# A change to a kernel

A Trainium2 kernel in raw Bass. Each change is traced through the code before it is run; then its result is given, and at the end why.

## The inputs

From the reference program:

~~~python
D_MODEL = 1024
BATCH = 1
SEQ = 512
DEPTH = 1
D_MIX = 1024
POOL_WINDOWS = (2, 4, 8, 16)
POOL_WIDTH = 512
POOL_GROUP = POOL_WIDTH // len(POOL_WINDOWS)
N_HEADS = 8
N_KV_HEADS = 2
HEAD_DIM = 64
ATTN_WIDTH = N_HEADS * HEAD_DIM
KV_WIDTH = N_KV_HEADS * HEAD_DIM
N_IDX_HEADS = 8
IDX_DIM = 64
TOPK_MAX = 256
ROPE_THETA = 10000.0
Q_BLOCK = 128
EPS = 1e-6
SPLITS = (POOL_WIDTH, POOL_WIDTH, ATTN_WIDTH, KV_WIDTH, KV_WIDTH, ATTN_WIDTH,
          N_IDX_HEADS * IDX_DIM, IDX_DIM, N_IDX_HEADS)
D_IN_PROJ = 2888
PLE_DIM = 256
MLA_HEADS = 8
QK_NOPE_DIM = 64
QK_ROPE_DIM = 32
V_HEAD_DIM = 64
Q_LORA_RANK = 384
KV_LORA_RANK = 256
CONV_CHANNELS = 512
CONV_WIDTH = 31
MLA_WIDTH = MLA_HEADS * V_HEAD_DIM
D_MIX_2 = MLA_WIDTH + CONV_CHANNELS
IN_PROJ_DIM = Q_LORA_RANK + KV_LORA_RANK + QK_ROPE_DIM + 2 * CONV_CHANNELS
D_FF = 2816
FFN_CONV_WIDTH = 3
NORM_EPS = 1e-6
_drawn_inputs = setup_inputs
def setup_inputs(seed=0):
    out = dict(first_inputs(seed))
    for name, value in second_inputs(seed + 1).items():
        if name != "x":
            out[name + "_2"] = value
    return out
def setup_inputs(seed=0):
    import zlib
    import numpy as np
    out = dict(_drawn_inputs(seed))
    spreads = {}
    factors = {'b_ada': 4.308,
     'q_norm_w': 6.878,
     'k_norm_w': 7.204,
     'g_q_a_2': 6.939,
     'g_kv_a_2': 3.761,
     'conv_b_2': 32.814,
     'conv_ln_b_2': 55.007,
     'ffn_dw_b_2': 8.0,
     'g_ple_2': 3.846,
     'conv_ln_g_2': 8.0,
     'g_ffn_post_2': 2.74}
    for name, (base, spread) in spreads.items():
        noise = np.random.default_rng([zlib.crc32(name.encode()), seed]).standard_normal(out[name].shape)
        drawn = base * np.exp(spread * noise) if base else spread * noise
        out[name] = __import__('jax').numpy.asarray(drawn.astype(out[name].dtype))
    for name, factor in factors.items():
        out[name] = (out[name] * factor).astype(out[name].dtype)
    return out
~~~

## The kernel

This version passes the check below. Parts that the changes do not touch are left out, as marked.

~~~python
from contextlib import ExitStack
import concourse.bass as bass
import numpy as np
from concourse import mybir
ALU = mybir.AluOpType
ACT = mybir.ActivationFunctionType
F32 = mybir.dt.float32
F32R = mybir.dt.float32r
I32 = mybir.dt.int32
P = 128
T = 512
NT = T // P
D = 1024
KD = D // P
EPS = 1e-6
NEG = -1e30
TAKEN = -3e38
HD = 64
TOPK = min(256, T // 4)
FF = 2816
NJ = FF // P
CW = 31
# ... lines 23 to 28 stand in the diff
SOFF = {3: 0, 2: 512, 0: 896, 1: 1024}
TOFF = {0: 0, 1: 512, 3: 896, 2: 1024}
QB = (("n", 0), ("n", 1), ("r", 0), ("n", 2), ("n", 3), ("r", 1))
INV2PI = float(np.float32(1 / (2 * np.pi)))
ROUND = 1.5 * 2 ** 23
_c1 = 6.28125
TWOPI = (_c1, float(np.uint32(np.float32(2 * np.pi - _c1).view(np.uint32) & 0xFFFFF000).view(np.float32)))
TWOPI = TWOPI + (float(np.float32(2 * np.pi - TWOPI[0] - TWOPI[1])),)
PI32 = float(np.nextafter(np.float32(np.pi), np.float32(0)))
U0, GP0, Q0, K0, V0, GA0, QI0, KI0, WI0, E1 = 0, 512, 1024, 1536, 1664, 1792, 2304, 2816, 2880, 2888
C_ID, C_R64, C_R32, C_TRI, C_HS, C_ONE, C_FREQ, C_RC, C_COS, C_SIN, C_END = (
    0, 128, 256, 384, 896, 898, 900, 901, 917, 1429, 1941)
VECS = [("c", 8), ("norm_w", 8), ("b_ada", 24), ("pool_scale", 4), ("g_mix_pre_2", 8), ("g_mix_post_2", 8),
        ("g_ffn_pre_2", 8), ("g_ffn_post_2", 8), ("ffn_dw_b_2", 22), ("conv_b_2", 4), ("conv_ln_g_2", 4),
        ("conv_ln_b_2", 4), ("g_q_a_2", 3), ("g_kv_a_2", 2), ("q_norm_w", 1), ("k_norm_w", 1),
        ("ffn_dw_w_2", 66), ("conv_w_2", 124)]
NV = sum(n for _, n in VECS)
def stream():
    def cols(c0, c1):
        return np.arange(c0, c1)
    out = [("ada", [("w_ada", k * P, (k + 2) * P, np.concatenate([cols(c, c + 512), cols(D + c, D + c + 512)]))])
# ... lines 50 to 63 left out
    for c in range(2):
        heads = np.arange(4 * c, 4 * c + 4)[:, None] * 96
        w("w_q_b_2", (0, 384), np.concatenate([(heads + np.arange(HD)).ravel(), (heads + np.arange(HD, 96)).ravel()]))
    heads = np.arange(8)[:, None] * P
    w("w_kv_b_2", (0, 256), np.concatenate([(heads + np.arange(HD)).ravel(), (heads + np.arange(HD, P)).ravel()]))
# ... lines 69 to 79 left out
def constants():
    c = np.zeros((P, C_END), np.float32)
    c[:, C_ID:C_ID + P] = np.eye(P)
# ... lines 83 to 88 left out
    q, k = np.arange(P)[:, None], np.arange(P)[None, :]
    c[:, C_TRI + 384:C_TRI + 512] = np.where(k <= q, 0.0, NEG)
# ... lines 91 to 93 left out
    half = 16
    inv = (10000.0 ** (-np.arange(0, 32, 2, dtype=np.float32) / np.float32(32))).astype(np.float32)
    c[:, C_FREQ] = inv[np.arange(P) % half]
    c[:, C_RC:C_RC + 16] = 1.0 / np.arange(1, 17)
    freqs = (10000.0 ** (-np.arange(32, dtype=np.float32) / np.float32(32))).astype(np.float32)
    ang = (np.arange(T, dtype=np.float32)[None, :] * freqs[np.arange(P) % 32][:, None]).astype(np.float32)
    c[:, C_COS:C_COS + T] = np.cos(ang.astype(np.float64))
    c[:, C_SIN:C_SIN + T] = np.sin(ang.astype(np.float64))
    return c
def build(nc, a, out):
    ctx = ExitStack()
    with ctx:
        def sb(name, shape, dt=F32):
            return ctx.enter_context(nc.sbuf_tensor(name, shape, dt))
        def sem(name):
            return ctx.enter_context(nc.semaphore(name))
        spot = [(nc.sbuf_base + 63) // 64 * 64]
        def place(name, shape, dt=F32, at=None):
            size = int(np.prod(shape[1:])) * 4
# ... lines 113 to 117 left out
        wlo, _ = place("wlo", [P, RAWS, 2048], F32R, raw_at)
        whi, _ = place("whi", [P, HIS, 2048], F32R)
        R, _ = place("R", [P, KD, T])
        Bh, bh_at = place("Bh", [P, 8, T], F32R)
        Bl, bl_at = place("Bl", [P, 8, T], F32R)
        Bhf, _ = place("Bhf", [P, 8 * T], F32, bh_at)
        Blf, _ = place("Blf", [P, 8 * T], F32, bl_at)
        A, a_at = place("A", [P, 44 * T])
        Ar, _ = place("Ar", [P, 44 * T], F32R, a_at)
        M, _ = place("M", [P, 4 * T + 16])
        con, _ = place("con", [P, C_END])
        wpt, _ = place("wpt", [P, 4, P])
        vec, _ = place("vec", [P, NV])
        small, _ = place("small", [P, 400])
        nrm, _ = place("nrm", [P, 4, 40])
        assert spot[0] <= nc.sbuf_usable_end
        ps = ctx.enter_context(nc.psum_tensor("ps", [P, 8, 512], F32))
        def av(tile, n=1, w=T, of=A):
            lo = int(tile * T)
            return of[:, lo:lo + n * w].rearrange("p (n w) -> p n w", n=n)
        def ar(tile, n):
            return av(tile, n, of=Ar)
        ident = con[:, C_ID:C_ID + P]
        ones = con[:, C_ONE:C_ONE + 1]
        cosT, sinT = con[:, C_COS:C_COS + T], con[:, C_SIN:C_SIN + T]
        tri = con[:, C_TRI + 384:C_TRI + 512]
        rot64, rot32 = con[:, C_R64:C_R64 + P], con[:, C_R32:C_R32 + P]
# ... lines 145 to 148 left out
        def col(name, i=0, n=1):
            return vec[:, vat[name] + i:vat[name] + i + n]
# ... lines 151 to 165 left out
        qiT, kid, kiw, sc = av(0, 4), av(4)[:, 0], av(5)[:, 0], av(6, 4)
        qT, kdup, vtok, gat = av(10, 4), av(14, 2), av(16)[:, 0], av(17, 4)
# ... lines 168 to 172 left out
        pp = [A[:, 37 * T:37 * T + T + CP], A[:, 38 * T + CP:39 * T + 2 * CP]]
        acc = A[:, 40 * T:44 * T]
        gacc = M[:, 0:2 * T]
        t1, t2, rl = av(40)[:, 0], av(41)[:, 0], av(42, 2)
        kbx = av(43, 1)[:, 0].rearrange("p (t w) -> p t w", t=NT)
        vT, sqk = M[:, 2 * T:3 * T], M[:, 3 * T:4 * T]
        sqx = [vT, sqk]
        p1 = [A[:, 1280 * i:1280 * (i + 1)] for i in range(2)]
# ... lines 181 to 183 left out
        cpad = A[:, 0:4 * (T + CP)].rearrange("p (n w) -> p n w", n=4)
        cacc = av(4.25, 4)
        gt2, qa, kva = av(8.25, 2), av(10.25, 3), av(13.25, 2)
        qnh, qnl, kvh, kvl = ar(15.25, 3), ar(18.25, 3), ar(21.25, 2), ar(23.25, 2)
        qno, qro, kno, kro = av(25.25, 4), av(29.25, 2), av(31.25, 4), av(35.25)[:, 0]
        v2 = av(36.25, 4)
        s2a, s2b, s2c = av(40.25)[:, 0], av(41.25)[:, 0], av(42.25)[:, 0]
        sq2 = [s2a, s2b]
        p2 = [A[:, int(8.25 * T) + 1280 * i:int(8.25 * T) + 1280 * (i + 1)] for i in range(2)]
        pT2 = [A[:, int(13.25 * T) + 1280 * i:int(13.25 * T) + 1280 * (i + 1)] for i in range(2)]
# ... lines 194 to 199 stand in the diff
        up = M[:, 3 * T + 16:4 * T + 16]
        rBf = sinT
        fo = Bhf[:, :].rearrange("p (n w) -> p n w", n=8)
        etok, htok, otok = av(0, 4, D), av(8, 4, D), av(32, 4, D)
        h3h, h3l = ar(16, 8), ar(24, 8)
        pTf = Blf[:, 0:2 * T].rearrange("p (k n) -> p k n", k=2)
        pTh, pTl = Bl[:, 2:4, :], Bl[:, 4:6, :]
        grow = Blf[:, 6 * T:8 * T]
# ... lines 208 to 212 left out
        wchunk = [i for i, c in enumerate(chunks) if c[0] == "w"]
        wnum = {ci: w for w, ci in enumerate(wchunk)}
# ... lines 215 to 217 left out
        plan = ([("kiw", "A")] + [("qi", "A")] * 4 + [("k", "A"), ("vT", "A")] + [("q", "A")] * 4
# ... lines 219 to 222 left out
        aplan = ([("n0", "A"), ("mod", "D"), ("mod", "D"), ("kirot", "D"), ("wiT", "D")] + [("qirot", "D")] * 4
                 + [("idx", "A")] * 24 + [("gmod", "D"), ("krot", "D")] + [("qrot", "D")] * 4
                 + [("kb", "D"), ("vtok", "A")] + [("pool", "D")] * 4
                 + [("n2", "A"), ("krrot", "D"), ("n3", "D"), ("n4", "D")] + [("q2rot", "D")] * 2
                 + [("lnm", "D"), ("lnv", "D"), ("n6", "D"), ("n7", "A"), ("n8", "D")])
        def takers(order):
            first, done, count = {}, [], {"A": 0, "D": 0}
            for i, (name, e) in enumerate(order):
# ... lines 231 to 237 left out
        chunk_end = [int(x) for x in np.cumsum(per_chunk)]
        s_raw = [sem(f"s_raw{i}") for i in range(RAWS)]
        s_hi = sem("s_hi")
        s_lo = sem("s_lo")
        s_half = sem("s_half")
        s_blk = sem("s_blk")
        s_ev = {"A": sem("s_evA"), "D": sem("s_evD")}
        s_aux = sem("s_aux")
        s_aev = {"A": sem("s_aevA"), "D": sem("s_aevD")}
        s_con, s_trig, s_vec, s_wp = sem("s_con"), sem("s_trig"), sem("s_vec"), sem("s_wp")
        s_x = [sem(f"s_x{i}") for i in range(4)]
        s_pos, s_p, s_grow, s_out = sem("s_pos"), sem("s_p"), sem("s_grow"), sem("s_out")
        dch, ach, pch = sem("dve_chain"), sem("act_chain"), sem("pool_chain")
        s_csil = sem("s_csil")
        s_v, s_rt, s_rs = sem("s_v"), sem("s_rt"), sem("s_rs")
        s_sq, s_cs = sem("s_sq"), sem("s_cs")
        s_mod = sem("s_mod")
        s_xr = sem("s_xr")
        s_hh, s_hl = sem("s_hh"), sem("s_hl")
        s_ki, s_kid, s_qi = sem("s_ki"), sem("s_kid"), sem("s_qi")
        s_idx = sem("s_idx")
        s_kd, s_qr = sem("s_kd"), sem("s_qr")
        s_pool, s_pld = sem("s_pool"), sem("s_pld")
        s_qk, s_msk, s_nb, s_exp = sem("s_qk"), sem("s_msk"), sem("s_nb"), sem("s_exp")
        s_pn, s_pt, s_pc, s_pv = sem("s_pn"), sem("s_pt"), sem("s_pc"), sem("s_pv")
# ... lines 263 to 268 stand in the diff
        s_pTh, s_pTl, s_h3, s_ot = sem("s_pTh"), sem("s_pTl"), sem("s_h3"), sem("s_ot")
        def bank(name, i):
            return (first[name] + i) % 4
        def took(eng, name, i):
            e, v = done_at[first[name] + i]
            eng.wait_ge(s_ev[e], v)
        def abank(name, i=0):
            return 5 + (afirst[name] + i) % 3
        def atook(eng, name, i=0):
            e, v = adone_at[afirst[name] + i]
            eng.wait_ge(s_aev[e], v)
# ... lines 280 to 290 left out
        def obank(pair):
            return 3 if pair % 2 == 0 else 7
        block = ctx.enter_context(nc.Block())
        @block.sync
        def _(sp):
            sp.dma_start(vec[:, :], a["vecs"]).then_inc(s_vec, 16)
            for i in range(4):
                sp.dma_start(R[:, 2 * i:2 * i + 2, :], a["xT"][2 * i:2 * i + 2].rearrange("k p t -> p k t")) \
                    .then_inc(s_x[i], 16)
                if i == 0:
                    sp.dma_start(con[:, 0:C_COS], a["con"][:, 0:C_COS]).then_inc(s_con, 16)
            for ci, (kind, src, k, n) in enumerate(chunks):
                if ci == 10:
                    sp.dma_start(con[:, C_COS:C_END], a["con"][:, C_COS:C_END]).then_inc(s_trig, 16)
# ... lines 305 to 309 left out
                sp.dma_start(raw[:, ci % RAWS, 0:k * n], src).then_inc(s_raw[ci % RAWS], 16)
# ... lines 311 to 319 left out
        def _(g):
            pc = [0]
            def link(ins):
                pc[0] += 1
                ins.then_inc(pch, 1)
                g.wait_ge(pch, pc[0])
# ... lines 326 to 329 left out
            for i in range(2):
                ins = g.memset(pp[i][:, 0:CP], 0.0)
                link(ins)
            for grp in range(4):
                took(g, "u", grp)
                if grp:
                    g.wait_ge(s_pld, grp)
                link(g.tensor_copy(pp[0][:, CP:CP + 1], uT[:, grp, 0:1]))
                for step in range(grp + 1):
                    d = 1 << step
                    src, dst = pp[(step + 1) % 2], pp[step % 2]
                    if step == 0:
                        ins = g.tensor_tensor(dst[:, CP + 1:CP + T], uT[:, grp, 1:T], uT[:, grp, 0:T - 1], ALU.add)
                    else:
                        ins = g.tensor_tensor(dst[:, CP:CP + T], src[:, CP:CP + T], src[:, CP - d:CP - d + T], ALU.add)
# ... lines 345 to 357 stand in the diff
        @block.scalar
        def _(act):
            f = nc.scalar.activation
            ac, hw, sqn, rt = [0], [0], [0], [0]
            def link(ins):
                ac[0] += 1
                ins.then_inc(ach, 1)
                act.wait_ge(ach, ac[0])
            def hi(n=1):
                for _ in range(n):
# ... lines 368 to 375 left out
            def square(tile, src, signal=None, depth=1):
                if sqn[0] >= depth:
                    act.wait_ge(s_cs, sqn[0] - depth + 1)
                sqn[0] += 1
                return f(tile, src, ACT.Square).then_inc(signal or s_sq, 1)
# ... lines 381 to 386 left out
            f(csil, col("c", 0, 8), ACT.Silu).then_inc(s_csil, 1)
# ... lines 388 to 409 left out
            src = filled(act, "k", 0)
            link(f(kraw, src, ACT.Copy, scale=col("k_norm_w")))
            square(sqk, src, evA, depth=1)
            f(vT, filled(act, "vT", 0), ACT.Copy).then_inc(evA, 1)
            for n in range(24):
                w = (n // 8 + 2) * P
                src = afilled(act, "idx", n)
                if n >= 2:
                    act.wait_ge(s_idx, n - 1)
                f(rl[:, n % 2, 0:w], src[:, 0:w], ACT.Relu, scale=HD ** -0.5).then_inc(s_aev["A"], 1)
# ... lines 420 to 422 left out
            for i in range(4):
                src = filled(act, "q", i)
                link(f(qT[:, i, :], src, ACT.Copy, scale=col("q_norm_w")))
                square(gat[:, i, :], src, evA, 99)
                if i % 2:
                    hi(1)
            for i in range(2):
                if i == 0:
                    act.wait_ge(s_cs, 11)
# ... lines 432 to 437 left out
            atook(act, "kb")
# ... lines 439 to 441 left out
            f(vtok, afilled(act, "vtok"), ACT.Copy).then_inc(s_aev["A"], 1)
# ... lines 443 to 451 left out
            for i in range(4):
                atook(act, "pool", i)
                f(pmh[:, i, :], uT[:, i, :], ACT.Copy).then_inc(s_mh, 1)
            def attention(base, scale_of, p, pT, out_pair):
                def evac(h):
                    for b, wd in enumerate((512, 512, 256)):
                        act.wait_ge(s_pt, base * 24 + 3 * h + b + 1)
                        if b == 0 and h >= 2:
                            act.wait_ge(s_pv, base * 8 + h - 1)
                        f(pT[h % 2][:, 512 * b:512 * b + wd], ps[:, b, 0:wd], ACT.Copy).then_inc(s_pc, 1)
                for h in range(8):
                    act.wait_ge(s_nb, base * 8 + h + 1)
                    for qt in QORD:
                        o, w = SOFF[qt], (qt + 1) * P
                        f(p[h % 2][:, o:o + w], p[h % 2][:, o:o + w], ACT.Exp, bias=nb[:, h % 2, qt:qt + 1],
                          scale=scale_of(h, qt), accum_out=sm[:, h % 2, qt:qt + 1]).then_inc(s_exp, 1)
                    if h:
                        evac(h - 1)
                    if h >= 3 and h % 2:
                        out_pair(h // 2 - 1)
                evac(7)
                out_pair(3)
            def out1(pair):
                act.wait_ge(s_ao, pair + 1)
                f(aoh[:, pair, :], ao, ACT.Copy).then_inc(s_mh, 1)
            attention(0, lambda h, qt: rqs[:, qt, h:h + 1], p1, pT1, out1)
            for k in range(KD):
                took(act, "y", k)
                f(Bh[:, k, :], R[:, k, :], ACT.Copy, scale=col("g_mix_pre_2", k)).then_inc(s_hh, 1)
                square(sqy[k % 2], R[:, k, :], depth=2)
                if k % 2:
                    hi(1)
            root()
            f(rB, afilled(act, "n2"), ACT.Copy).then_inc(s_aev["A"], 1)
            for j in range(4):
                took(act, "in2", 4 * (j // 2) + j % 2)
                f(gt2[:, j % 2, :], gt2[:, j % 2, :], ACT.Sigmoid).then_inc(s_sg, 1)
# ... lines 489 to 496 stand in the diff
                square(sq2[i % 2], qa[:, i, :], depth=2)
            hi(1)
            took(act, "in2", 10)
            square(sq2[0], qa[:, 2, :], depth=2)
            took(act, "in2", 11)
            square(sq2[1], kva[:, 0, :], depth=2)
            hi(1)
            took(act, "in2", 12)
# ... lines 505 to 507 left out
            for i in range(3):
                act.wait_ge(s_qn, i + 1) if i < 2 else atook(act, "n3")
                f(qnh[:, i, :], qa[:, i, :], ACT.Copy).then_inc(s_hh, 1)
            for i in range(2):
                act.wait_ge(s_qn, 3) if i < 1 else atook(act, "n4")
# ... lines 513 to 517 left out
            for i, (what, n) in enumerate(QB):
# ... lines 519 to 526 left out
            def out2(pair):
                act.wait_ge(s_pv, 8 + 2 * pair + 2)
                f(Bh[:, pair, :], ps[:, obank(pair), :], ACT.Copy).then_inc(s_mh, 1)
            attention(1, lambda h, qt: SCALE2, p2, pT2, out2)
            for j in range(4):
                act.wait_ge(s_ln, j + 1) if j < 3 else atook(act, "lnm")
                square(sq2[j % 2], cacc[:, j, :], depth=2)
            root()
            for j in range(4):
                act.wait_ge(s_ln2, j + 1) if j < 3 else atook(act, "lnv")
                link(f(cacc[:, j, :], cacc[:, j, :], ACT.Silu, scale=col("conv_ln_g_2", j),
                       bias=col("conv_ln_b_2", j)))
                f(Bh[:, 4 + j, :], cacc[:, j, :], ACT.Copy).then_inc(s_mh, 1)
# ... lines 540 to 545 left out
            for k in range(KD):
                act.wait_ge(s_h2, k + 1)
                f(Bh[:, k, :], R[:, k, :], ACT.Copy, scale=col("g_ffn_pre_2", k)).then_inc(s_hh, 1)
# ... lines 549 to 567 left out
            for i in range(8):
                t, hf = i // 2, i % 2
                src = filled(act, "e", i)
                link(f(etok[:, t, 512 * hf:512 * hf + 512], src, ACT.Copy))
                ins = f(cosT, src, ACT.Square, accum_out=sse[:, t, hf:hf + 1])
# ... lines 573 to 579 left out
            for i in range(16):
                c, t = i // 4, i % 4
                src = filled(act, "plg", i) if i < 4 else filled(act, "plh", i - 4)
                f(otok[:, t, c * 256:(c + 1) * 256], src[:, 0:256], ACT.Sigmoid).then_inc(evA, 1)
# ... lines 584 to 587 left out
        def _(pe):
# ... lines 589 to 610 left out
            def weights(w, sel):
# ... lines 612 to 615 left out
                lo = wlo[:, ci % RAWS, 0:k * n].rearrange("p (k n) -> p k n", k=k)
# ... lines 617 to 640 left out
            def sum_sq(tile, k, n, free=None, via=None):
# ... lines 642 to 648 left out
                sums(tile, k, n).then_inc(s_cs, 1)
# ... lines 650 to 682 left out
            def turn(name, i, rot, src, of):
                took(pe, *of)
                mm(abegin(name, i), rot, src, start=True, stop=True).then_inc(s_aux, 1)
# ... lines 686 to 692 left out
            for n in range(24):
                qt, h = n // 8 + 1, n % 8
# ... lines 695 to 706 left out
            head_sums(0, sqk, ("k", 0)).then_inc(s_cs, 1)
            for i in range(3):
                head_sums(1 + i, gat[:, i, :], ("q", i)).then_inc(s_cs, 1)
            chunk([("ga", 0), ("ga", 1)])
            head_sums(4, gat[:, 3, :], ("q", 3)).then_inc(s_cs, 1)
# ... lines 712 to 742 left out
            def attention(base, scores, values, p, pT, pair_free):
                def qk(h):
                    for n, qt in enumerate(QORD):
                        b = (4, 5, 5, 6)[n]
                        if h and n != 2:
                            pe.wait_ge(s_msk, base * 32 + 4 * (h - 1) + (1, 3, 3, 4)[n])
                        o = SOFF[qt] % 512
                        scores(h, qt, ps[:, b, o:o + (qt + 1) * P]).then_inc(s_qk, 1)
                def turn_p(h):
                    pe.wait_ge(s_pn, base * 32 + 4 * h + 4)
                    for b, kts in enumerate(((0,), (1, 3), (2,))):
                        if h:
                            pe.wait_ge(s_pc, base * 24 + 3 * (h - 1) + b + 1)
                        for kt in kts:
                            for qt in range(kt, NT):
                                o = TOFF[kt] % 512 + P * (qt - kt)
                                s = SOFF[qt] + P * kt
                                ins = nc.tensor.transpose(ps[:, b, o:o + P], p[h % 2][:, s:s + P], ident)
                        ins.then_inc(s_pt, 1)
                def pv(h):
                    if h % 2 == 0 and h >= 4:
                        pe.wait_ge(*pair_free(h // 2 - 2))
                    pe.wait_ge(s_pc, base * 24 + 3 * h + 3)
                    for kt in range(NT):
                        ins = mm(ps[HD * (h % 2):HD * (h % 2) + HD, obank(h // 2), P * kt:T], values(h, kt),
                                 pT[h % 2][:, TOFF[kt]:TOFF[kt] + T - P * kt], start=(kt == 0), stop=(kt == NT - 1),
                                 skip_group_check=True)
                    ins.then_inc(s_pv, 1)
                qk(0)
                for h in range(8):
                    if h < 7:
                        qk(h + 1)
                    if h:
                        pv(h - 1)
                    turn_p(h)
                pv(7)
            def scores1(h, qt, dst):
                b0 = HD * (h % 2)
                return mm(dst, qT[b0:b0 + HD, h // 2, qt * P:(qt + 1) * P], kdup[b0:b0 + HD, h // 4, 0:(qt + 1) * P],
                          start=True, stop=True)
            for i in range(4):
                took(pe, "gp", i)
            for i in range(2, 4):
                atook(pe, "pool", i)
            pe.wait_ge(s_kd, 4)
            pe.wait_ge(s_qr, 4)
            attention(0, scores1, lambda h, kt: vtok[:, kt * P + HD * (h // 4):kt * P + HD * (h // 4) + HD], p1, pT1,
                      lambda pair: (s_ao, pair + 1))
            mixer1 = ([(pmh[:, k, :], pml[:, k, :], (s_ml, k + 1)) for k in range(4)]
                      + [(aoh[:, k, :], aol[:, k, :], (s_ml, k + 5)) for k in range(4)])
# ... lines 793 to 828 left out
            for t in range(NT):
                wts = weights(w[0], cols_of(512, 1024))
                dst = begin("v2", t)
                for k in range(2):
                    sl = slice(t * P, (t + 1) * P)
                    (wh, wl), (xh, xl, _) = wts[k], kvn[k]
# ... lines 835 to 839 left out
            def scores2(h, qt, dst):
                b0, r0 = HD * (h % 2), 32 * (h % 4)
                q0, n = qt * P, (qt + 1) * P
                mm(dst, qno[b0:b0 + HD, h // 2, q0:q0 + P], kno[b0:b0 + HD, h // 2, 0:n], start=True, stop=False)
                return mm(dst, qro[r0:r0 + 32, h // 4, q0:q0 + P], kro[r0:r0 + 32, 0:n], start=False, stop=True,
                          tile_position=(r0, 0))
            for i in range(4):
                took(pe, "v2", i)
            atook(pe, "q2rot", 1)
            pe.wait_ge(s_kr4, 3)
            pe.wait_ge(s_q2, 2)
            attention(1, scores2, lambda h, kt: v2[:, kt, HD * h:HD * h + HD], p2, pT2,
                      lambda pair: (s_ml, 8 + pair + 1))
# ... lines 853 to 859 stand in the diff
            for i in range(4):
                dst = begin("mix", i)
                wts = weights(w[0] + i // 2, cols_of(P * (i % 2), P * (i % 2) + P))
                halves.append((dst, wts))
                product(dst, wts, mixer2, 0, 4, stop=False)
                if i == 1:
                    pe.wait_ge(s_mu, 1)
                    spread("lnm", mu)
# ... lines 868 to 885 left out
            pair = [(begin("ffn", i), weights(w[0], cols_of(P * i, P * i + P))) for i in range(2)]
            for k in range(KD):
                for i in range(2):
                    ins = product(*pair[i], h2, k, k + 1, start=(k == 0), stop=(k == KD - 1))
# ... lines 890 to 945 left out
        def _(dve):
            v = nc.vector
            dc, lw, ci_at, nn = [0], [0], [0], [0]
            evD, aevD = s_ev["D"], s_aev["D"]
            def link(ins):
                dc[0] += 1
                ins.then_inc(dch, 1)
                dve.wait_ge(dch, dc[0])
            def lo(n=1):
                for _ in range(n):
                    w = lw[0]
                    ci = wchunk[w]
                    assert ci == ci_at[0], (ci, ci_at[0])
                    dve.wait_ge(s_hi, w + 1)
                    k, m = chunks[ci][2:]
                    src = raw[:, ci % RAWS, 0:k * m]
                    v.tensor_tensor(wlo[:, ci % RAWS, 0:k * m], src, whi[:, w % HIS, 0:k * m].bitcast(F32),
                                    ALU.subtract).then_inc(s_lo, 1)
                    lw[0] += 1
                    ci_at[0] += 1
            def ada(dst, k0, parts, width, cont):
                ci = ci_at[0]
                dve.wait_ge(s_raw[ci % RAWS], landed[ci])
                for i in range(parts):
                    src = raw[:, ci % RAWS, i * width:(i + 1) * width]
                    c = csil[:, k0 + i:k0 + i + 1]
                    if i == 0 and not cont:
                        ins = v.tensor_scalar(dst, src, c, None, ALU.mult)
                    else:
                        ins = v.scalar_tensor_tensor(dst, src, c, dst, ALU.mult, ALU.add)
# ... lines 976 to 980 left out
            def variance(src, n, count=NT):
                v.tensor_scalar(nrm[:, 0, 0:count], src, 1.0 / n, EPS, ALU.mult, ALU.add).then_inc(s_v, 1)
# ... lines 983 to 991 left out
            def norm(summed, count, idx):
                dve.wait_ge(s_cs, summed)
# ... lines 994 to 1006 left out
            def modulation(g):
                mod = afilled(dve, "mod", g)
                v.tensor_tensor(halves(mtmp)[:, g], mod[:, 0:8].rearrange("p (a c) -> p a c", a=2),
                                halves(col("b_ada", 0, 16))[:, g], ALU.add).then_inc(aevD, 1)
                atook(dve, "mod", g)
                v.scalar_tensor_tensor(mcol[:, 4 * g:4 * g + 4], mtmp[:, 8 + 4 * g:12 + 4 * g], 1.0,
                                       col("norm_w", 4 * g, 4), ALU.add, ALU.mult).then_inc(s_mod, 1)
# ... lines 1014 to 1046 left out
            def topk(n):
                for _ in range(n):
                    qt, r = tk[0] // (TOPK // 8) + 1, tk[0] % (TOPK // 8)
                    s = sc[:, qt, 0:(qt + 1) * P]
# ... lines 1051 to 1055 left out
            for n in range(24):
                qt, h = n // 8 + 1, n % 8
                wd = (qt + 1) * P
                atook(dve, "idx", n)
                dst, r, wcol = sc[:, qt, 0:wd], rl[:, n % 2, 0:wd], wiT[:, qt, h:h + 1]
                if h == 0:
                    v.tensor_scalar(dst, r, wcol, None, ALU.mult).then_inc(s_idx, 1)
                else:
                    dve.wait_ge(s_idx, n)
                    v.scalar_tensor_tensor(dst, r, wcol, dst, ALU.mult, ALU.add).then_inc(s_idx, 1)
                if n in (8, 12):
                    ada(gacc, n // 2, 2, D, True)
                if n in (16, 20):
                    lo(1)
                elif n > 16 and n != 23:
                    topk(1)
                if h == 7:
                    dve.wait_ge(s_idx, n + 1)
                    diag = sc[:, qt, qt * P:wd]
                    link(v.tensor_tensor(diag, diag, tri, ALU.add))
            lo(1)
            topk(9)
            lo(1)
            topk(11)
            lo(1)
            topk(2)
            gm = afilled(dve, "gmod")
            v.tensor_tensor(gtcol, gm[:, 0:8], col("b_ada", 16, 8), ALU.add).then_inc(aevD, 1)
            took(dve, "k", 0)
            link(rope(kraw, kraw, "krot", 0))
            took(dve, "q", 0)
            rope(qT[:, 0, :], qT[:, 0, :], "qrot", 0).then_inc(s_qr, 1)
            dve.wait_ge(s_cs, 13)
# ... lines 1089 to 1097 left out
            for i in range(1, 4):
                dve.wait_ge(s_qr, i)
                took(dve, "q", i)
                rope(qT[:, i, :], qT[:, i, :], "qrot", i).then_inc(s_qr, 1)
            v.tensor_tensor(kraw, kraw, afilled(dve, "kb"), ALU.mult).then_inc(aevD, 1)
            lo(1)
            topk(5)
            lo(1)
            topk(2)
            def pooled(g):
                wdw = 2 << g
                S = pp[g % 2][:, CP:CP + T]
                dve.wait_ge(s_pool, g + 1)
                took(dve, "u", g)
                link(v.tensor_tensor(t1[:, 0:wdw], S[:, 0:wdw], con[:, C_RC:C_RC + wdw], ALU.mult))
# ... lines 1113 to 1115 left out
            def mixed(g):
                dve.wait_ge(s_pld, g + 1)
                m = afilled(dve, "pool", g)
                took(dve, "gp", g)
                v.scalar_tensor_tensor(uT[:, g, :], m, col("pool_scale", g), gp[:, g, :], ALU.mult,
# ... lines 1121 to 1123 left out
            lo(1)
# ... lines 1125 to 1128 left out
            lo(1)
            pooled(3)
            topk(3 * TOPK // 8 - tk[0])
            lo(1)
            for g in range(4):
                mixed(g)
            for g in range(4):
                dve.wait_ge(s_mh, g + 1)
                v.tensor_tensor(pml[:, g, :], uT[:, g, :], pmh[:, g, :].bitcast(F32), ALU.subtract).then_inc(s_ml, 1)
            def attention(base, mask, negate, p, take_pair, out_pair, between):
                def masked(h):
                    if h >= 2:
                        dve.wait_ge(s_pt, base * 24 + 3 * (h - 1))
                    for n, qt in enumerate(QORD):
                        o, wd = SOFF[qt], (qt + 1) * P
                        dve.wait_ge(s_qk, base * 32 + 4 * h + (1, 3, 3, 4)[n])
                        b = (4, 5, 5, 6)[n]
                        v.tensor_tensor_reduce(out=p[h % 2][:, o:o + wd], in0=ps[:, b, o % 512:o % 512 + wd],
                                               in1=mask(qt), scale=1.0, scalar=-3e38, op0=ALU.add, op1=ALU.max,
                                               accum_out=mx[:, h % 2, qt:qt + 1]).then_inc(s_msk, 1)
                    dve.wait_ge(s_msk, base * 32 + 4 * h + 4)
                    negate(h).then_inc(s_nb, 1)
                def normalised(h):
                    dve.wait_ge(s_exp, base * 32 + 4 * h + 4)
                    link(v.reciprocal(rsm[:, h % 2, :], sm[:, h % 2, :]))
                    for qt in QORD:
                        o, wd = SOFF[qt], (qt + 1) * P
                        s = p[h % 2][:, o:o + wd]
                        v.tensor_scalar(s, s, rsm[:, h % 2, qt:qt + 1], None, ALU.mult).then_inc(s_pn, 1)
                masked(0)
                for h in range(8):
                    between(h)
                    if h >= 3 and h % 2:
                        take_pair(h // 2 - 1)
                    normalised(h)
                    if h < 7:
                        masked(h + 1)
                    if h >= 3 and h % 2:
# ... lines 1167 to 1172 stand in the diff
                dve.wait_ge(s_pv, 2 * pair + 2)
                if pair:
                    dve.wait_ge(s_ml, 4 + pair)
                v.tensor_tensor(ao, ps[:, obank(pair), :], gat[:, pair, :], ALU.mult).then_inc(s_ao, 1)
# ... lines 1177 to 1183 stand in the diff
                took(dve, "y", k)
                dve.wait_ge(s_hh, 8 + k + 1)
                v.scalar_tensor_tensor(Bl[:, k, :], R[:, k, :], col("g_mix_pre_2", k), Bh[:, k, :].bitcast(F32),
                                       ALU.mult, ALU.subtract).then_inc(s_hl, 1)
                if k % 2:
                    lo(1)
            norm(21, D, 2)
# ... lines 1191 to 1246 stand in the diff
            norm(24, 384, 3)
            norm(26, 256, 4)
            dve.wait_ge(s_tab, 2)
            rope(kro, kro, "krrot", 0, tmp=(s2c, tmpa)).then_inc(s_kr, 1)
            b = afilled(dve, "n3")
            for i in range(3):
                v.scalar_tensor_tensor(qa[:, i, :], qa[:, i, :], col("g_q_a_2", i), b, ALU.mult, ALU.mult) \
                    .then_inc(s_qn if i < 2 else aevD, 1)
            b = afilled(dve, "n4")
            for i in range(2):
                v.scalar_tensor_tensor(kva[:, i, :], kva[:, i, :], col("g_kv_a_2", i), b, ALU.mult, ALU.mult) \
# ... lines 1258 to 1264 left out
            lo(1)
            conv(2)
            lo(1)
            conv(6)
            for i in range(2):
                took(dve, "qb", 3 * i + 2)
                rope(qro[:, i, :], qro[:, i, :], "q2rot", i, tmp=(s2c, tmpa)).then_inc(s_q2, 1)
                if i == 0:
                    lo(1)
                dve.wait_ge(s_q2, i + 1)
            conv(6)
            lo(1)
            def negate2(h):
                return v.tensor_scalar(nb[:, h % 2, :], mx[:, h % 2, :], -SCALE2, None, ALU.mult)
            def out2(pair):
# ... lines 1280 to 1286 stand in the diff
            b = afilled(dve, "lnm")
            for j in range(4):
                v.tensor_tensor(cacc[:, j, :], cacc[:, j, :], b, ALU.subtract).then_inc(s_ln if j < 3 else aevD, 1)
            norm(30, 512, 5)
            b = afilled(dve, "lnv")
            for j in range(4):
                v.tensor_tensor(cacc[:, j, :], cacc[:, j, :], b, ALU.mult).then_inc(s_ln2 if j < 3 else aevD, 1)
            for j in range(4):
                dve.wait_ge(s_mh, 12 + j + 1)
                v.tensor_tensor(Bl[:, 4 + j, :], cacc[:, j, :], Bh[:, 4 + j, :].bitcast(F32),
                                ALU.subtract).then_inc(s_ml, 1)
            lo(4)
            norm(38, D, 6)
            b = afilled(dve, "n6")
            def low2(k):
                dve.wait_ge(s_hh, 21 + k + 1)
                v.scalar_tensor_tensor(Bl[:, k, :], R[:, k, :], col("g_ffn_pre_2", k), Bh[:, k, :].bitcast(F32),
                                       ALU.mult, ALU.subtract).then_inc(s_hl, 1)
            for k in range(KD):
                ins = v.scalar_tensor_tensor(mix[:, k, :], mix[:, k, :], col("g_mix_post_2", k), b, ALU.mult, ALU.mult)
                if k < KD - 1:
                    link(ins)
                else:
                    ins.then_inc(aevD, 1)
                    atook(dve, "n6")
                v.tensor_tensor(R[:, k, :], R[:, k, :], mix[:, k, :], ALU.add).then_inc(s_h2, 1)
# ... lines 1313 to 1317 left out
            atook(dve, "n7")
            link(v.memset(zg[:, 0:16], 0.0))
            for j in range(NJ):
# ... lines 1321 to 1326 left out
                took(dve, "ffn", 2 * j)
                link(v.tensor_scalar(c, zg[:, 16:16 + T], col("ffn_dw_w_2", 2 * NJ + j), col("ffn_dw_b_2", j),
                                     ALU.mult, ALU.add))
                link(v.scalar_tensor_tensor(c, zg[:, 15:15 + T], col("ffn_dw_w_2", NJ + j), c, ALU.mult, ALU.add))
                v.scalar_tensor_tensor(c, zg[:, 14:14 + T], col("ffn_dw_w_2", j), c, ALU.mult,
                                       ALU.add).then_inc(s_z, 1)
# ... lines 1333 to 1336 left out
                took(dve, "ffn", 2 * j + 1)
                v.tensor_tensor(c, c, up, ALU.mult).then_inc(s_fd, 1)
                lo(1)
                dve.wait_ge(s_fh, j + 1)
                v.tensor_tensor(fl[:, j, :], c, fh[:, j, :].bitcast(F32), ALU.subtract).then_inc(s_fl, 1)
            for e in range(KD):
                lo(1)
# ... lines 1344 to 1348 left out
                lo(1)
# ... lines 1350 to 1354 left out
            for k in range(KD):
                ins = v.scalar_tensor_tensor(fo[:, k, :], fo[:, k, :], col("g_ffn_post_2", k), b, ALU.mult, ALU.mult)
                if k < KD - 1:
                    link(ins)
                else:
                    ins.then_inc(aevD, 1)
                    atook(dve, "n8")
                v.tensor_tensor(R[:, k, :], R[:, k, :], fo[:, k, :], ALU.add).then_inc(s_h3, 1)
                dve.wait_ge(s_h3, k + 1)
                if k == 2:
                    lo(1)
# ... lines 1366 to 1368 left out
            took(dve, "e", 7)
            link(v.tensor_tensor(mu, sse[:, :, 0], sse[:, :, 1], ALU.add))
# ... lines 1371 to 1379 left out
            took(dve, "h3", 7)
            for i in range(16):
                c, t = i // 4, i % 4
                if i == 0:
                    lo(1)
                took(dve, *(("plg", i) if i < 4 else ("plh", i - 4)))
                cl = slice(c * 256, (c + 1) * 256)
                link(v.tensor_tensor(otok[:, t, cl], otok[:, t, cl], etok[:, t, cl], ALU.mult))
                v.tensor_tensor(otok[:, t, cl], otok[:, t, cl], htok[:, t, cl], ALU.add).then_inc(s_ot, 1)
            assert lw[0] == len(wchunk), (lw[0], len(wchunk))
            assert tk[0] == 3 * TOPK // 8
def kernel(**inputs):
# ... lines 1392 to 1394 left out
    get = {name: np.ascontiguousarray(v) for name, v in inputs.items()}
    arrays = {}
    arrays["xT"] = np.ascontiguousarray(get["x"][0].T).reshape(KD, P, T)
    arrays["pT"] = np.ascontiguousarray(get["p_2"][0, 0].T).reshape(2, P, T)
    rows = []
    for name, n in VECS:
        v = get[name].reshape(-1)
        if name in ("q_norm_w", "k_norm_w"):
            v = np.concatenate([v, v])
        rows.append(v.reshape(n, P))
    arrays["vecs"] = np.ascontiguousarray(np.concatenate(rows).T)
    pieces = []
    for _, parts in stream():
        tiles = [get[name][0][r0:r1][:, cols].reshape((r1 - r0) // P, P, len(cols)) for name, r0, r1, cols in parts]
        pieces.append(np.concatenate(tiles, axis=2).transpose(1, 0, 2).reshape(-1))
# ... lines 1410 to 1420 left out
~~~

## The check

Each version is built for the chip and then run in the instruction-level simulator with its race detector on. The run must end, and the outputs must be finite and agree with the reference within bounds. A version can fail by a data race, a semaphore race, a deadlock, NaN or inf, wrong values, a read of memory that it has not written, or a refusal by the build. The simulator fills memory that was never written with NaN and refuses most reads of bytes that still belong to an earlier tile. The race detector takes semaphore waits and drains, with what follows from them, as order. Queue order serves between TensorE's matmuls and transposes, except in the row-tile case below; on another engine it does not order a compute instruction's write after an earlier compute instruction's read, whatever the distance. It also counts as data races, when nothing orders them, two engines on one PSUM bank and 32-partition quadrant, reads included; two matmuls from different row tiles of one tiling mode into one bank and quadrant; and two Pool instructions in which different Q7 cores both read or both write the same 16 partitions, the cores being counted from each operand's start partition. A wait on an engine's compute instruction covers its earlier compute instructions. Most reads of SBUF or PSUM bytes last written under another tensor's name are refused, padding included.

## Change 1, to the kernel above

~~~diff
--- before.py
+++ after.py
@@ -23,6 +23,7 @@
 CP = 32
 SCALE1 = HD ** -0.5
 SCALE2 = 96 ** -0.5
+DVE_CONV = 3
 RAWS = 3
 HIS = 3
 QORD = (3, 2, 0, 1)
@@ -194,6 +195,7 @@
         mix = av(25.25, 8)
         rB, tmpa = M[:, 0:T], M[:, T:2 * T]
         posi, posf = M[:, 2 * T:3 * T].bitcast(I32), M[:, 3 * T:4 * T]
+        turns = M[:, 2 * T:3 * T]
         fh, fl = ar(0, NJ), ar(NJ, NJ)
         zg = M[:, 0:T + 16]
         cv = [M[:, T + 16:2 * T + 16], M[:, 2 * T + 16:3 * T + 16]]
@@ -263,6 +265,7 @@
         s_ao = sem("s_ao")
         s_mh, s_ml = sem("s_mh"), sem("s_ml")
         s_ang, s_tab, s_sg = sem("s_ang"), sem("s_tab"), sem("s_sg")
+        s_cp, s_cvp = sem("s_cp"), sem("s_cvp")
         s_cpz, s_qn, s_kr, s_kr4, s_q2 = sem("s_cpz"), sem("s_qn"), sem("s_kr"), sem("s_kr4"), sem("s_q2")
         s_cv, s_mus, s_mu, s_ln, s_ln2 = sem("s_cv"), sem("s_mus"), sem("s_mu"), sem("s_ln"), sem("s_ln2")
         s_h2, s_z, s_gl, s_fd, s_fh, s_fl = sem("s_h2"), sem("s_z"), sem("s_gl"), sem("s_fd"), sem("s_fh"), sem("s_fl")
@@ -345,13 +348,30 @@
                     if step < grp:
                         link(ins)
                 ins.then_inc(s_pool, 1)
+            took(g, "vT", 0)
+            g.wait_ge(s_cs, 9)
+            atook(g, "vtok")
+            g.dma_start(posi, a["positions_2"].partition_broadcast(P)).then_inc(s_pos, 16)
             took(g, "y", 0)
-            g.dma_start(posi, a["positions_2"].partition_broadcast(P)).then_inc(s_pos, 16)
             for j in range(4):
                 ins = g.memset(cpad[:, j, 0:CP], 0.0)
                 if j < 3:
                     link(ins)
             ins.then_inc(s_cpz, 1)
+            for n, j in enumerate(range(DVE_CONV, 4)):
+                g.wait_ge(s_cp, n + 1)
+                for t in range(CW):
+                    src = cpad[:, j, CP - (CW - 1) + t:CP - (CW - 1) + t + T]
+                    wcol = col("conv_w_2", t * 4 + j)
+                    if t == 0:
+                        link(g.tensor_scalar(cacc[:, j, :], src, wcol, col("conv_b_2", j), ALU.mult, ALU.add))
+                    else:
+                        link(g.tensor_scalar(turns, src, wcol, None, ALU.mult))
+                        ins = g.tensor_tensor(cacc[:, j, :], cacc[:, j, :], turns, ALU.add)
+                        if t < CW - 1:
+                            link(ins)
+                        else:
+                            ins.then_inc(s_cvp, 1)
             g.wait_ge(s_blk, first["down"])
             g.dma_start(pTf, a["pT"].rearrange("k p t -> p k t")).then_inc(s_p, 16)
             g.dma_start(grow, a["g_ple_2"][0].partition_broadcast(P)).then_inc(s_grow, 16)
@@ -489,8 +509,8 @@
                 if j % 2:
                     hi(2)
             act.wait_ge(s_ang, 2)
-            f(sinT, s2a, ACT.Sin).then_inc(s_tab, 1)
-            f(cosT, s2b, ACT.Sin).then_inc(s_tab, 1)
+            f(sinT, sinT, ACT.Sin).then_inc(s_tab, 1)
+            f(cosT, cosT, ACT.Sin).then_inc(s_tab, 1)
             act.wait_ge(s_tab, 2)
             for i in range(2):
                 took(act, "in2", 8 + i)
@@ -853,7 +873,7 @@
             mixer2 = [(Bh[:, k, :], Bl[:, k, :], (s_ml, 8 + k + 1)) for k in range(KD)]
             pe.wait_ge(s_v, 5)
             for j in range(4):
-                pe.wait_ge(s_cv, j + 1)
+                pe.wait_ge(s_cv, j + 1) if j < DVE_CONV else pe.wait_ge(s_cvp, j - DVE_CONV + 1)
                 ins = sums(cacc[:, j, :], j, 4)
             ins.then_inc(s_mus, 1)
             halves = []
@@ -1167,6 +1187,24 @@
                         out_pair(h // 2 - 1)
                 take_pair(3)
                 out_pair(3)
+            def angles(h):
+                if h == 0:
+                    dve.wait_ge(s_pos, 16)
+                    dve.wait_ge(s_qr, 4)
+                    link(v.tensor_copy(posf, posi))
+                    link(v.tensor_scalar(posf, posf, con[:, C_FREQ:C_FREQ + 1], None, ALU.mult))
+                if h in (1, 3):
+                    link(v.tensor_scalar(turns, posf, INV2PI, 0.0 if h == 1 else 0.25, ALU.mult, ALU.add))
+                    link(v.tensor_scalar(turns, turns, ROUND, None, ALU.add))
+                    link(v.tensor_scalar(turns, turns, -ROUND, None, ALU.add))
+                if h in (2, 4):
+                    dst, quarter = (sinT, 0.0) if h == 2 else (cosT, 0.25)
+                    src = posf
+                    for part in TWOPI:
+                        link(v.scalar_tensor_tensor(dst, turns, -part, src, ALU.mult, ALU.add))
+                        src = dst
+                    link(v.tensor_scalar(dst, dst, quarter * 2 * np.pi, PI32, ALU.add, ALU.min))
+                    v.tensor_scalar(dst, dst, -PI32, None, ALU.max).then_inc(s_ang, 1)
             def negate1(h):
                 return v.scalar_tensor_tensor(nb[:, h % 2, :], mx[:, h % 2, :], -1.0, rqs[:, :, h], ALU.mult, ALU.mult)
             def take1(pair):
@@ -1177,7 +1215,8 @@
             def out1(pair):
                 dve.wait_ge(s_mh, 4 + pair + 1)
                 v.tensor_tensor(aol[:, pair, :], ao, aoh[:, pair, :].bitcast(F32), ALU.subtract).then_inc(s_ml, 1)
-            attention(0, lambda qt: tri if qt == 0 else sc[:, qt, 0:(qt + 1) * P], negate1, p1, take1, out1, lambda h: lo(h == 2))
+            attention(0, lambda qt: tri if qt == 0 else sc[:, qt, 0:(qt + 1) * P], negate1, p1, take1, out1,
+                      lambda h: (lo(h == 2), angles(h)))
             for k in range(KD):
                 v.scalar_tensor_tensor(R[:, k, :], filled(dve, "y", k), gtcol[:, k:k + 1], R[:, k, :], ALU.mult,
                                        ALU.add).then_inc(evD, 1)
@@ -1191,56 +1230,51 @@
             atook(dve, "n2")
             def tmul(dst, i, signal):
                 v.tensor_tensor(dst, filled(dve, "in2", i), rB, ALU.mult).then_inc(signal, 1)
-            cs = [0]
+            cs, tap_at = [0], [0] * 4
             def conv(n):
-                for _ in range(n):
-                    if cs[0] == 4 * CW:
-                        return
-                    j, t = cs[0] // CW, cs[0] % CW
+                for _ in range(min(n, DVE_CONV * CW - cs[0])):
+                    j, t = (cs[0] % 2, cs[0] // 2) if cs[0] < 2 * CW else (cs[0] // CW, cs[0] % CW)
                     src = cpad[:, j, CP - (CW - 1) + t:CP - (CW - 1) + t + T]
                     wcol = col("conv_w_2", t * 4 + j)
                     if t == 0:
-                        link(v.tensor_scalar(cacc[:, j, :], src, wcol, col("conv_b_2", j), ALU.mult, ALU.add))
-                    elif t < CW - 1:
-                        link(v.scalar_tensor_tensor(cacc[:, j, :], src, wcol, cacc[:, j, :], ALU.mult, ALU.add))
+                        ins = v.tensor_scalar(cacc[:, j, :], src, wcol, col("conv_b_2", j), ALU.mult, ALU.add)
                     else:
-                        v.scalar_tensor_tensor(cacc[:, j, :], src, wcol, cacc[:, j, :], ALU.mult,
-                                               ALU.add).then_inc(s_cv, 1)
+                        dve.wait_ge(dch, tap_at[j])
+                        ins = v.scalar_tensor_tensor(cacc[:, j, :], src, wcol, cacc[:, j, :], ALU.mult, ALU.add)
+                    if t < CW - 1:
+                        ins.then_inc(dch, 1)
+                        dc[0] += 1
+                        tap_at[j] = dc[0]
+                    else:
+                        ins.then_inc(s_cv, 1)
                     cs[0] += 1
             dve.wait_ge(s_cpz, 1)
             for half in range(2):
                 for i in range(2):
                     tmul(gt2[:, i, :], 4 * half + i, evD)
                 lo(1)
-                if half == 0:
-                    dve.wait_ge(s_pos, 16)
-                    link(v.tensor_copy(posf, posi))
-                    link(v.tensor_scalar(posf, posf, con[:, C_FREQ:C_FREQ + 1], None, ALU.mult))
-                    for dst, quarter in ((s2a, 0.0), (s2b, 0.25)):
-                        link(v.tensor_scalar(s2c, posf, INV2PI, quarter, ALU.mult, ALU.add))
-                        link(v.tensor_scalar(s2c, s2c, ROUND, None, ALU.add))
-                        link(v.tensor_scalar(s2c, s2c, -ROUND, None, ALU.add))
-                        src = posf
-                        for part in TWOPI:
-                            link(v.scalar_tensor_tensor(dst, s2c, -part, src, ALU.mult, ALU.add))
-                            src = dst
-                        link(v.tensor_scalar(dst, dst, quarter * 2 * np.pi, PI32, ALU.add, ALU.min))
-                        v.tensor_scalar(dst, dst, -PI32, None, ALU.max).then_inc(s_ang, 1)
+                conv(6)
                 for i in range(2):
+                    j = 2 * half + i
                     tmul(tmpa, 4 * half + 2 + i, evD)
                     took(dve, "in2", 4 * half + 2 + i)
-                    dve.wait_ge(s_sg, 2 * half + i + 1)
-                    link(v.tensor_tensor(cpad[:, 2 * half + i, CP:CP + T], tmpa, gt2[:, i, :], ALU.mult))
+                    dve.wait_ge(s_sg, j + 1)
+                    ins = v.tensor_tensor(cpad[:, j, CP:CP + T], tmpa, gt2[:, i, :], ALU.mult)
+                    if j < DVE_CONV:
+                        link(ins)
+                    else:
+                        ins.then_inc(s_cp, 1)
+                        dve.wait_ge(s_cp, j - DVE_CONV + 1)
                 lo(1)
-                conv(16)
-            conv(4)
+                conv(6)
             for i in range(2):
                 tmul(qa[:, i, :], 8 + i, evD)
             lo(1)
-            conv(6)
+            conv(5)
             tmul(qa[:, 2, :], 10, evD)
             tmul(kva[:, 0, :], 11, evD)
             lo(1)
+            conv(5)
             tmul(kva[:, 1, :], 12, evD)
             tmul(kro, 13, evD)
             took(dve, "in2", 13)
@@ -1280,7 +1314,7 @@
                 dve.wait_ge(s_mh, 8 + pair + 1)
                 v.tensor_tensor(Bl[:, pair, :], ps[:, obank(pair), :], Bh[:, pair, :].bitcast(F32),
                                 ALU.subtract).then_inc(s_ml, 1)
-            attention(1, lambda qt: con[:, C_TRI + 384 - P * qt:C_TRI + 512], negate2, p2, lambda pair: None, out2, lambda h: conv(8))
+            attention(1, lambda qt: con[:, C_TRI + 384 - P * qt:C_TRI + 512], negate2, p2, lambda pair: None, out2, lambda h: conv(6))
             conv(4 * CW)
             dve.wait_ge(s_mus, 1)
             v.tensor_scalar(mu, ps[:, 4, 0:NT], 1.0 / 512, None, ALU.mult).then_inc(s_mu, 1)
~~~

### Trace

1. Hunks in order.
 - Constants: `DVE_CONV = 3`; alias `turns = M[:, 2T:3T]`, the bytes of `posi` and `vT`.
 - Semaphores `s_cp`, `s_cvp`.
 - Pool: positions DMA moved ahead of `took(g, "y", 0)` behind three waits; new 31-tap loop for j = 3 on `cpad`, `turns`, `cacc`.
 - ACT: Sin now in place on `sinT`, `cosT` instead of from `s2a`, `s2b`.
 - PE: mean sums wait `s_cvp` for j = 3.
 - DVE: new `angles(h)`, called between heads of the first attention.
 - DVE: `conv` rewritten to interleave j = 0 and 1; `cpad` write signals `s_cp` for j = 3; the angle block removed; conv counts redistributed.
 - Second attention: `conv(6)` per head.

2. Positions DMA. It writes `M[:, 2T:3T]`. The earlier printed user is `vT`, which ACT writes and PE reads for `vtok`; `sqx = [vT, sqk]` also names those bytes. `took(g, "vT", 0)` covers ACT's write, `atook(g, "vtok")` follows PE's read, and `s_cs` at 9 (`head_sums(0, sqk, ...)` raises the ninth) covers the earlier squares. Where `ao` lies is in left-out lines, so its overlap with M cannot be told from here.

3. `angles`. At h = 0 DVE waits `s_pos` 16 and `s_qr` 4. Could this hang? Pool must finish its pool loop, which needs `u` and `s_pld`; DVE's `pooled(3)` and `mixed` come before attention, so Pool gets through. `posf` is the `sqk` bytes; DVE waited `s_cs` 13 earlier, above the 9 of PE's read. At h = 1, `turns` overwrites `posi` after the linked copy. At h = 2, `sinT` is overwritten; the first-mixer ropes that read it are on DVE, and `s_qr` 4 covers them. h = 3 rewrites `turns` after linked readers, h = 4 fills `cosT`. Each gives one `s_ang`, and ACT waits for 2. Closed.

4. ACT's Sin in place. `sinT` and `cosT` are written by DVE before `s_ang` reaches 2, and `s_tab` 2 precedes rope on `kro`. `s2a` and `s2b` are now first written by the squares and no longer read before that. No unwritten read.

5. Pool conv. One pass: j = 3, `g.wait_ge(s_cp, 1)`. Are the operands legal? All are SBUF, with fp32 [P, 1] scalars; the Trainium skill bars GpSimd from PSUM, and none is used. The left pad of `cpad[:, 3]` is written by the unlinked fourth memset, but DVE waited `s_cpz` before the instruction that raises `s_cp`, so the order goes through DVE. Inside, t = 0 is linked; t = 1: `turns` linked, add linked; t = 30: the add raises `s_cvp` to 1. PE waits `s_cvp` ≥ 3 − 3 + 1 = 1. FFN's `cv` and `up` reuse M only after the mixer, which needs `s_mus`, which follows `s_cvp`. Closed.

6. `conv` arithmetic. The limit is 3·31 = 93. cs = 0 gives (j, t) = (0, 0); cs = 1 gives (1, 0); cs = 5 gives (1, 2); cs = 60 and 61 give t = 30 for j = 0 and 1, raising `s_cv` to 1 and 2; cs = 62 gives (2, 0); cs = 92 gives (2, 30), `s_cv` 3. `tap_at[j]` holds the chain value of that j's previous tap, and the wait on `dch` keeps the in-place update ordered. The final `conv(4 * CW)` drains the rest. The counts agree.

7. Where are the calls relative to the `cpad` writes? The new loop runs, for half = 0: two `tmul(gt2...)`, `lo(1)`, `conv(6)`, and only then `for i in range(2)` with `v.tensor_tensor(cpad[:, j, CP:CP + T], tmpa, gt2[:, i, :], ALU.mult)`. Does the half = 0 call do anything? cs is 0, so `min(6, 93)` = 6 and it runs (0,0), (1,0), (0,1), (1,1), (0,2), (1,2). Tap 0 reads `cpad[:, 0, 2:514]`: columns 2 to 31 are Pool's zeros, columns 32 to 513 have no conv data yet. In the earlier version the first `conv(16)` came after both `cpad` writes. No line makes the call conditional on half.

8. What do those columns hold? `cpad` is A[:, 0:2176]; `p1` is A[:, 0:2560], two buffers of 1280. `SOFF` with widths 512, 384, 128, 256 fills each fully, so the columns hold finite normalised probabilities of head 6 from the first attention. All are views of tensor A, so the bytes are written and under the same name: neither NaN nor a refused read.

9. Does the detector object first? The stale reads follow the last `p1` writes: `s_pn`, then PE, then `s_pv`, on which DVE waited in `take1`. Pool's pads are covered by `s_cpz`. The later DVE write to `cpad[:, 0]` follows the six reads: `took(dve, "in2", 2)` waits for the completion of a `tmul` issued after them on DVE, and a wait on a compute instruction covers the engine's earlier compute instructions. So no race forms.

10. Effect. `cacc[:, 0]` and `cacc[:, 1]` receive taps 0, 1 and 2 from attention probabilities instead of the gated conv input; those taps are never redone, since cs advances to 6. Three of 31 taps are wrong in 256 of the 512 conv channels, and this goes through mean, variance, layer norm and Silu into the mixer output for essentially all tokens. For half = 1, `conv(6)` takes cs 12 to 17 on j = 0 and 1, already written; j = 2 first comes at cs = 62, well after its write.

11. Weighing. Steps 2 to 6 show no fault in the printed lines beyond the unseen place of `ao`. Step 7 is certain on every schedule, being DVE program order: taps computed from stale but finite, ordered bytes. The forecast is finite wrong values.

Verdict before the run: it gives wrong values (chance of passing: 4 in 100).

### Result

The version failed with a data race.

~~~text
PsumBankConflict: PSUM bank conflict (core 0): PE WRITE(ps) and the earlier DVE READ(ps) both use PSUM bank 3, partitions 0-31, and nothing orders them: the earlier instruction is DVE instruction #676 and engine PE is only synchronized with DVE instructions through #675.
Prior Instruction I-8617 : DVE TensorTensor wait:S[s_mh]>=11 out=[dt.float32r@Bl_54_set+1024:[[4096, 128], [1, 512]]] in=[dt.float32@ps_set+1536:[[4096, 128], [1, 512]], dt.float32@Bh_53_set+1024:[[4096, 128], [1, 512]]] op=AluOpType.subtract  update:S[s_ml]++1
Current Instruction I-4008 :  PE Matmult wait:S[s_ml]>=9 out=[dt.float32@ps_set+1536:[[4096, 128], [1, 512]]] in=[dt.float32r@Bh_53_set:[[4096, 128], [1, 512]], dt.float32r@whi_51_set+4096:[[6144, 128], [1, 128]]] start_tensor_calc=True stop_tensor_calc=False tile_size=(128, 128) tile_position=(0, 0) 
~~~

## Trying a fix

DVE #676 is `out2(2)`: behind `s_mh` 11 it reads `ps` bank 3, `obank(2)`. PE's matmul opens `mix` in bank 3 behind `s_ml` 9, pair 0 only; #676 raises `s_ml` to 11, and `pair_free` stops at pair 1. Formerly `s_cv` 4 came after attention. Printed taps now run 24 + 5 + 5 + 2 + 6 + 6 = 48, then 48 by h = 7: all 93 end before `out2(2)`, so `s_cv` 3 no longer covers it. The change's unconditional `conv(6)` supplies the six taps too many. It is also the fault of step 7: at half = 0 it reads `cpad` before its data. A repair must defer those taps and free the banks explicitly, since a tap count is no lasting guard. `s_ml` 12 before the `mix` blocks covers pairs 2 and 3, with ACT's reads through `s_mh`.

~~~diff
--- before.py
+++ after.py
@@ -877,4 +877,5 @@
                 ins = sums(cacc[:, j, :], j, 4)
             ins.then_inc(s_mus, 1)
+            pe.wait_ge(s_ml, 12)
             halves = []
             for i in range(4):
@@ -1254,5 +1255,6 @@
                     tmul(gt2[:, i, :], 4 * half + i, evD)
                 lo(1)
-                conv(6)
+                if half:
+                    conv(6)
                 for i in range(2):
                     j = 2 * half + i
~~~

The wait puts both engines' reads of banks 3 and 7 before the next writes. It cannot hang: `s_ml` 12 needs only `pv(7)` and ACT's copies, all issued without the mean, and the fourth product waits for it anyway. With `if half`, each tap follows its `cpad` write, and `conv(4 * CW)` drains whatever remains of 93. Remaining risk is a later race around Pool's `turns` or `cacc`, or in left-out lines, hidden so far; the printed orders look closed. Chance of passing: 86 in 100.

The patched version passed the check.

The run confirms that the two hunks together pass; neither was tested alone, and the patched version was not run on a chip. It cures both faults. By the printed counts `s_cv` 3 again follows `out2(3)`, so the `s_ml` wait adds no order now and gives up nothing; it guards against another shift of taps. The wait could also stand before the mean sums. What the change set out to do stays, less six early taps.

## Why change 1 failed

Deciding rule, from the PSUM page of the Trainium skill: two engines may not access one bank and quadrant at once, so a PE write and a DVE read there need an order. Before the change that order was a by-product of PE's fourth `s_cv` wait: the printed calls issued 56 taps before the second attention and 64 inside it, 120 of 124, and the rest followed it. Pool's `s_cvp` brings no such order. For the second fault, a tap must follow the write of its input.

On a chip nothing holds the matmul back. An overlap raises `PSUM_COLLISION` and spoils the read; an earlier write destroys pair 2 before its low half is taken.

The trace in hindsight. Step 6 went wrong: "The final `conv(4 * CW)` drains the rest. The counts agree." It checked the arithmetic of (j, t) but never counted where the last of the 93 taps falls; by the printed calls nothing is left to drain. No step asked what else the former fourth `s_cv` wait ordered for PE. `obank` gives bank 3 for even pairs, `bank` rotates mix over banks 0 to 3, and the first mixer entry waits for pair 0 alone, so the exposed read could be suspected; that the first mix tile takes bank 3 rests on left-out `plan` lines and is known from the message.

Step 9 tested races on `cpad` and `p1` alone, and step 11's claim that steps 2 to 6 show no fault is false.

Step 7's second fault is real by the code, but the run stopped on the race, so its wrong values were never shown. The patched version lacks it, since `if half:` skips that call at half 0.

To carry over. When work is rebalanced between engines or loop calls, recount at which call each completion increment now fires, and list every access the old, later increment ordered by accident, PSUM bank reads included.
